# A change to a kernel

A Trainium2 kernel in raw Bass. Each change is traced through the code before it is run; then its result is given, and at the end why.

## The inputs

From the reference program:

~~~python
D_MODEL = 1024
BATCH = 1
SEQ = 256
DEPTH = 2
N_HEADS = 16
N_KV_HEADS = 4
HEAD_DIM = D_MODEL // N_HEADS
GROUP = N_HEADS // N_KV_HEADS
QKV_DIM = (N_HEADS + 2 * N_KV_HEADS) * HEAD_DIM
ROT_DIM = HEAD_DIM // 4
ROPE_THETA = 500000.0
MOBA_BLOCK = 256
MOBA_TOPK = 3
MOBA_QCHUNK = 16
SWA_WINDOW = 128
D_FF = 3584
N_EXPERTS = 8
TOP_K = 2
PLE_DIM = 256
LN_EPS = 1e-5
N_EVEN = (DEPTH + 1) // 2
N_ODD = DEPTH // 2
DN_HEADS = 4
DN_HEAD_DIM = 128
DN_WIDTH = DN_HEADS * DN_HEAD_DIM
DN_CONV = 4
DN_CHUNK = 64
SWA_HEADS = 8
SWA_HEAD_DIM = 64
SWA_WIDTH = SWA_HEADS * SWA_HEAD_DIM
DILATED_CONFIGS = ((128, 1), (512, 4), (2048, 16))
ATTN_BLOCK = 128
ROPE_DIM = SWA_HEAD_DIM // 4
D_MIX = DN_WIDTH + SWA_WIDTH
IN_SPLITS = (3 * DN_WIDTH, DN_WIDTH, DN_HEADS, DN_HEADS, SWA_WIDTH, SWA_WIDTH, SWA_WIDTH)
IN_WIDTH = sum(IN_SPLITS)
D_FF_2 = 2816
FFN_CONV = 3
NORM_EPS = 1e-6
_drawn_inputs = setup_inputs
def setup_inputs(seed=0):
    out = dict(first_inputs(seed))
    for name, value in second_inputs(seed + 1).items():
        if name != "x":
            out[name + "_2"] = value
    return out
def setup_inputs(seed=0):
    import zlib
    import numpy as np
    out = dict(_drawn_inputs(seed))
    spreads = {}
    factors = {'sinks': 5.671, 'post_ffn_norm_2': 3.32}
    for name, (base, spread) in spreads.items():
        noise = np.random.default_rng([zlib.crc32(name.encode()), seed]).standard_normal(out[name].shape)
        drawn = base * np.exp(spread * noise) if base else spread * noise
        out[name] = __import__('jax').numpy.asarray(drawn.astype(out[name].dtype))
    for name, factor in factors.items():
        out[name] = (out[name] * factor).astype(out[name].dtype)
    return out
~~~

## The kernel

This version passes the check below. Parts that the changes do not touch are left out, as marked.

~~~python
from contextlib import ExitStack
import numpy as np
import concourse.bass as bass
from concourse import mybir
F32R = mybir.dt.float32r
F32 = mybir.dt.float32
I32 = mybir.dt.int32
ALU = mybir.AluOpType
ACT = mybir.ActivationFunctionType
AXX = mybir.AxisListType.X
P = 128
S = 256
NT = S // P
DM = 1024
KC = DM // P
NHEAD = 16
# ... lines 17 to 19 left out
NE = 8
UNIT = 2048
RAW = 6
SPLIT = 3
# ... lines 24 to 50 left out
        same = (p // (2 * b)) == (f // (2 * b))
# ... lines 52 to 54 left out
def constants():
# ... lines 56 to 62 left out
    parts["iota"] = np.broadcast_to(np.arange(S)[None, :], (P, S))
# ... lines 64 to 67 left out
    ang = np.arange(S, dtype=np.float32)[:, None] * inv2[None, :]
# ... lines 69 to 73 left out
    at, cols, n = {}, [], 0
    for name, a in parts.items():
        a = np.asarray(a, dtype=np.float32)
        at[name] = (n, a.shape[1])
        n += a.shape[1]
        cols.append(a)
    return np.ascontiguousarray(np.concatenate(cols, axis=1)), at
class Plan:
    def __init__(self):
        self.value, self.per, self.in_loop, self.opens = {}, {}, set(), {}
class Events:
    def __init__(self, nc, ctx, plan, tag):
        self.nc, self.ctx, self.plan, self.tag = nc, ctx, plan, tag
        self.turn, self.marked, self.seen = None, None, 0
    def new(self, name, step=1):
        return Event(self, name, step)
    def loop(self, turn):
        return Turns(self, turn)
class Turns:
# ... lines 93 to 96 left out
    def __exit__(self, *_):
        ev = self.events
        for event, n in ev.marked.items():
            ev.plan.per[event.name] = n
            event.n += (NE - 1) * n
        ev.turn = ev.marked = None
class Event:
    counts = False
    def __init__(self, events, name, step):
        self.ev, self.name, self.step, self.n = events, events.tag + name, step, 0
        self.sem = events.ctx.enter_context(events.nc.semaphore(self.name)) if step else None
    def _turns(self):
        per = self.ev.plan.per.get(self.name, 0)
        return self.ev.turn * per if self.ev.turn is not None and per else 0
    def mark(self, *key):
        self.n += self.step or 1
        if self.ev.marked is not None:
            self.ev.marked[self] = self.ev.marked.get(self, 0) + (self.step or 1)
            self.ev.plan.in_loop.add((self.name, key))
        self.ev.plan.value[self.name, key] = self.n
        return self.sem, self.step
    def at(self, *key):
        v = self.ev.plan.value.get((self.name, key), 1)
        if self.counts:
            self.ev.seen = max(self.ev.seen, v + (self.ev.turn is None and (self.name, key) in self.ev.plan.in_loop)
                               * (NE - 1) * self.ev.plan.per.get(self.name, 0))
        if self.ev.turn is not None:
            return self.sem, v + self._turns()
        if (self.name, key) in self.ev.plan.in_loop:
            v += (NE - 1) * self.ev.plan.per.get(self.name, 0)
        return self.sem, v
    def last(self):
        return self.sem, self.n + self._turns()
class Groups(Event):
    counts = True
class Free(Event):
    def opened(self, groups):
        opens = self.ev.plan.opens.setdefault(self.name, [])
# ... lines 135 to 137 left out
        if self.ev.marked is not None:
            self.ev.marked[self] = self.ev.marked.get(self, 0) + 1
        opens.append((groups.n, self.n))
        return n, n + turns
    def mark(self, *key):
        use = 1
        for before, n in self.ev.plan.opens.get(self.name, ()):
            if before < self.ev.seen:
                use = max(use, n)
        self.ev.plan.value[self.name, key] = use
        if self.ev.marked is not None:
            self.ev.plan.in_loop.add((self.name, key))
        return self.sem, 1
def build_program(nc, A, plan, debug=None):
    cst_np, cst_at = constants()
    NC = cst_np.shape[1]
    with ExitStack() as ctx:
        def sb(name, shape, dt=F32):
            return ctx.enter_context(nc.sbuf_tensor(name, shape, dt))
        raw = sb("raw", [P, RAW, UNIT])
# ... lines 158 to 160 left out
        X = sb("X", [P, NT, DM])
        R = sb("R", [P, NT, DM])
        xT = [sb(f"xT_{part}", [P, KC, S], F32R) for part in ("hi", "lo")]
# ... lines 164 to 170 left out
        pos_i = sb("pos_i", [P, NT], I32)
# ... lines 172 to 192 left out
        Rf = R[:, :, :].rearrange("p t d -> p (t d)")
# ... lines 194 to 210 left out
        moe = carve(0, [("sel", (NT, P)), ("selg", (NT, P)), ("sgT", (S,)), ("sg", (2, 512)), ("h", (2, 512)),
# ... lines 212 to 233 left out
        sinks = sm(NHEAD)
# ... lines 235 to 241 left out
        flag_f = sm(1)
# ... lines 243 to 248 left out
        wr = sb("wr", [P, KC, NE])
        wba = sb("wba", [P, KC, 8])
        wr_s = [sb(f"wr_{part}", [P, KC, NE], F32R) for part in ("hi", "lo")]
# ... lines 252 to 256 left out
        def events(tag):
            ev = Events(nc, ctx, plan, tag)
# ... lines 259 to 263 left out
            E.dve = ev.new("dve_step")
            E.act = ev.new("act_step")
            E.loaded = [ev.new(f"loaded{s}", 16) for s in range(RAW)]
            E.hi = ev.new("hi_ready")
            E.lo = ev.new("lo_ready")
            return E
        M = events("")
        V = events("ovf_")
        for event in V.free + [V.groups]:
            event.n = 1
        ev = M.ev
        x_ready = ev.new("x_ready")
        params = ev.new("params_loaded", 16)
        consts = ev.new("consts_loaded", 16)
        vecs = [ev.new(f"vec_loaded{s}", 16) for s in range(VSLOTS)]
        vec_used = ev.new("vec_used")
        mask_in = ev.new("mask_loaded", 16)
        xs_ready = ev.new("xT_split")
        wsmall = ev.new("small_weights_split")
        stored = ev.new("stored", 16)
        probs, roped, maxed, exped = ev.new("probs"), ev.new("roped"), ev.new("maxed"), ev.new("exped")
        stats, rooted, prenorm, hidden = ev.new("stats"), ev.new("rooted"), ev.new("prenorm"), ev.new("hidden")
        member, decided, flag_done = ev.new("member"), ev.new("decided"), ev.new("flag_done")
        angles, angles_done = ev.new("angles"), ev.new("angles_done")
        squares, decay, normed, inverse, gated = (ev.new("squares"), ev.new("decay"), ev.new("normed"), ev.new("inverse"),
                                                  ev.new("gated"))
        def overflow_done():
            return V.free[3].at("ovf", "sc", 1, 1)
        def stream_order():
            for L in range(4):
                if L < 2:
                    yield from [(("qkv", L, i), "wu_qkv", (L, i)) for i in range(6)]
                    yield from [(("wo", L, i), "wu_o", (L, i)) for i in range(4)]
                else:
                    yield from [(("in", L, i), "wu_in", (L - 2, i)) for i in range(14)]
                    yield from [(("wo", L, i), "wu_out", (L - 2, i)) for i in range(4)]
                if L == 1:
                    yield (("experts",), None, None)
# ... lines 302 to 329 left out
        for key, arr, idx in stream_order():
            if key == ("experts",):
                expert_base = n
# ... lines 333 to 336 left out
        whole = {unit_at["pp", L] for L in range(2)}
        last_read = plan.value.setdefault("last_read", {})
        after = expert_base + NE * TURN
# ... lines 340 to 353 left out
        def index(key, base=None):
            return unit_at[key] if base is None else base + order.index(key)
        order = [k for k, _, _ in EXPERT]
        def unit(E, pe, key, base=None):
# ... lines 358 to 366 left out
        def split_hi(E, ac, i):
            src = wait_loaded(E, ac, i)
            back = i - SPLIT - (1 if any(i - SPLIT <= w < i for w in whole) else 0)
            if E is V and i < SPLIT:
                ac.wait_ge(E.groups.sem, 1 + E.ev.turn * plan.per.get("ovf_groups", 0))
            elif back >= 0:
                ac.wait_ge(*reader(E, back))
            nc.scalar.copy(w_hi[:, place(i), :], src).then_inc(*E.hi.mark("unit", i))
        def split_lo(E, ve, i):
            ve.wait_ge(*E.hi.at("unit", i))
            nc.vector.tensor_tensor(w_lo[:, place(i), :], raw[:, i % RAW, :], w_hi[:, place(i), :].bitcast(F32), ALU.subtract) \
                .then_inc(*E.lo.mark("unit", i))
        def ahead(E, split, eng, key, base=None):
# ... lines 380 to 382 left out
            j = i + SPLIT
            if E is V and j >= TURN:
                return
            if E is M and base is None and i < expert_base <= j:
# ... lines 387 to 391 left out
            if j < n_units:
                split(E, eng, j)
        n_units = n
        block = ctx.enter_context(nc.Block())
        @block.sync
        def _(sp):
            for key, arr, idx in stream_order():
                if key == ("experts",):
                    sp.wait_ge(*M.lo.at("unit", expert_base - 1))
                    sp.wait_ge(*flag_done.at())
                    r = sp.value_load(flag_i[0:1, 0:1], min_val=0, max_val=1)
                    with sp.If(r > 0):
                        with sp.Fori(0, NE) as e:
                            with V.ev.loop(e):
                                sp.wait_ge(V.groups.sem, e * plan.per.get("ovf_groups", 0) + 1)
                                for j, (ekey, earr, eidx) in enumerate(EXPERT):
                                    if j >= RAW:
                                        sp.wait_ge(*V.lo.at("unit", j - RAW))
                                    sp.dma_start(raw[:, j % RAW, :], A[earr][e, eidx[0], eidx[1]]) \
                                        .then_inc(*V.loaded[j % RAW].mark())
                        sp.wait_ge(*overflow_done())
                    with sp.Fori(0, NE) as e:
                        with ev.loop(e):
                            for j, (ekey, earr, eidx) in enumerate(EXPERT):
                                i = expert_base + j
                                sem, v = M.lo.at("unit", expert_base + (j - RAW) % TURN)
                                sp.wait_ge(sem, v - plan.per.get("lo_ready", 0) if j < RAW else v)
                                sp.dma_start(raw[:, i % RAW, :], A[earr][e, eidx[0], eidx[1]]) \
# ... lines 420 to 422 left out
                if i >= RAW:
                    old = i - RAW
                    if expert_base <= old < after:
                        old = expert_base + (old - expert_base) % TURN
                    sp.wait_ge(*(reader(M, old) if old in whole else M.lo.at("unit", key_of(old))))
                src = A[arr][idx] if len(idx) > 1 else A[arr][idx[0]]
                sp.dma_start(raw[:, i % RAW, :], src).then_inc(*M.loaded[i % RAW].mark())
            sp.wait_ge(*x_ready.at(3, "ffn", 1))
            sp.dma_start(A["out"].rearrange("(t p) d -> p t d", p=P), X[:, :, :]).then_inc(*stored.mark())
            sp.wait_ge(*stored.at())
        @block.gpsimd
        def _(gp):
            def load(*loads):
                for dst, src, key in loads:
                    gp.dma_start(dst, src).then_inc(*params.mark())
                for dst, src, key in loads:
                    plan.value[params.name, key] = params.n
            def load_vec(v):
                s = v % VSLOTS
                if v >= VSLOTS:
                    old = v - VSLOTS
                    if old % 2 == 0 or old > 8:
                        gp.wait_ge(*vec_used.at(old))
                    else:
                        gp.wait_ge(*x_ready.at(old // 4, "mix" if old % 4 == 1 else "ffn", 1))
                gp.dma_start(vec[:, s, :], A["vecs"][v]).then_inc(*vecs[s].mark())
            def load_mask(n):
                gp.dma_start(msk[:, :], A["masks"][n]).then_inc(*mask_in.mark())
            def load_layer(L):
                gp.wait_ge(*params.last())
                load((wba[:, :, :], A["wba"][L - 2], ("wba", L)), (cw[:, :, :], A["cw"][L - 2], ("cw", L)),
                     (fcw[:, :, :], A["fcw"][L - 2], ("fcw", L)), (prew[:, :, :], A["prew"][L - 2], ("prew", L)),
                     (onorm[:, :], A["onorm"][L - 2], ("onorm", L)))
            gp.dma_start(cst[:, :], A["cst"]).then_inc(*consts.mark())
            load((pos_i[:, :], A["positions"], ("pos",)), (sinks, A["sinks"], ("sinks",)),
                 (Rf, A["xT"].rearrange("p c n -> p (c n)"), ("xT",)),
                 (X[:, :, :], A["x"].rearrange("(t p) d -> p t d", p=P), ("X",)),
                 (alog, A["alog"], ("alog",)), (dtb, A["dtb"], ("dtb",)), (wr[:, :, :], A["wr"], ("wr",)))
            load_mask(0)
            load_vec(0)
            load_vec(1)
            for L in range(2):
                gp.wait_ge(*maxed.at(L, NHEAD - 1))
                load_mask(1 if L == 0 else 3)
                load_vec(4 * L + 2)
                load_vec(4 * L + 3)
                gp.wait_ge(*params.last())
                load((pT, A["pT"][L], ("pT", L)))
# ... lines 471 to 474 left out
            for L in (2, 3):
                gp.wait_ge(*inverse.at(L, LEVELS - 1, "LT", 1))
                load_mask(2)
                gp.wait_ge(*maxed.at(L, 7))
                load_vec(2 * L + 4)
                load_vec(2 * L + 5)
                if L == 2:
                    load_mask(3)
                    gp.wait_ge(*x_ready.at(2, "ffn", 1))
                    load_layer(3)
            if debug:
                k = 0
                for L, w in debug["dump"]:
                    gp.wait_ge(*x_ready.at(L, w, 1))
                    gp.dma_start(A["dbg"][k].rearrange("(t p) d -> p t d", p=P), X[:, :, :]).then_inc(*stored.mark("dbg", k))
                    k += 1
        @block.tensor
        def _(pe):
# ... lines 493 to 511 left out
            def part(name, L, units, n, lhs, b0, i, t):
# ... lines 513 to 518 left out
                last = (name, L, n, t) if i else ("unit",) + key
                if i or t:
                    mm.then_inc(*M.groups.mark(*last))
# ... lines 522 to 544 left out
            def attention(L, heads, kchunk, out0):
                def scores(h):
# ... lines 547 to 551 left out
                    nc.tensor.matmul(o[:, P:3 * P], q[:, P:S], k[:, :], start=True, stop=True) \
                        .then_inc(*M.groups.mark("sc", L, h))
# ... lines 554 to 592 left out
            def xT_ready(stage):
                for t in range(NT):
                    for g in range(2):
                        if stage[0] < 2:
                            pe.wait_ge(*M.free[2 * t + g].at("xT", stage, t, g))
                        else:
                            pe.wait_ge(*xs_ready.at(stage, t, g))
# ... lines 600 to 622 left out
            def router():
                pe.wait_ge(*wsmall.at("wr"))
# ... lines 625 to 632 left out
                nc.tensor.matmul(o[:, 0:NE], C("before"), memb[:, 0, :], start=True, stop=True)
                nc.tensor.matmul(o[:, NE:2 * NE], ones, memb[:, 0, :], start=True, stop=False)
                nc.tensor.matmul(o[:, NE:2 * NE], C("before"), memb[:, 1, :], start=False, stop=True)
# ... lines 636 to 650 left out
            def scatter(E, tag, which):
                for t in range(NT):
                    for nb in range(2):
                        o = open_bank(E, 2 * t + nb)
                        nc.tensor.matmul(o[:, :], moe["sgT"][:, t * P:(t + 1) * P], moe["ye"][:, nb * 512:(nb + 1) * 512],
                                         start=True, stop=True).then_inc(*E.groups.mark(tag, which, "sc", t, nb))
            def experts(E, tag, base):
# ... lines 658 to 718 left out
            def delta(L):
# ... lines 720 to 723 left out
                pe.wait_ge(*wsmall.at("wba", L))
# ... lines 725 to 770 left out
                for n in range(LEVELS):
                    for t in range(NT):
# ... lines 773 to 780 left out
                        mm.then_inc(*M.groups.mark("lv", L, n, "X", t))
# ... lines 782 to 785 left out
                    for t in range(NT):
                        pe.wait_ge(*M.free[t].at("lv", L, n, "X", t))
# ... lines 788 to 827 left out
                for h in range(DN_H):
                    mm = nc.tensor.matmul(o[:, h * P:(h + 1) * P], dn["cv"][:, h, P:S], dn["state"][:, h, :], start=True, stop=True)
# ... lines 830 to 835 left out
                for t in range(NT):
                    pe.wait_ge(*gated.at(L, t))
                    o = open_bank(M, t)
                    for h in range(DN_H):
                        mm = nc.tensor.transpose(o[:, h * P:(h + 1) * P], dn["o"][:, t * DN_H + h, :], ident)
                    mm.then_inc(*M.groups.mark("oT", L, t))
            pe.wait_ge(*consts.at())
            for L in range(2):
                if L == 0:
                    pe.wait_ge(*xs_ready.at("first"))
                else:
                    transposes((L, "in"), X, lambda t: x_ready.at(0, "ple", t))
                    xT_ready((L, "in"))
                linear("qkv", L, 3, xT)
                turn_qk(L, 8)
                attention(L, NHEAD, lambda h: h // 4, 0)
                for j in range(8):
                    pe.wait_ge(*M.free[2 + j % 2].at("pv", L, j))
                linear("wo", L, 2, aT)
                transposes((L, "mix"), X, lambda t: x_ready.at(L, "mix", t))
# ... lines 856 to 858 left out
                else:
# ... lines 860 to 862 left out
                    with pe.If(r > 0):
                        with pe.Fori(0, NE) as e:
                            with V.ev.loop(e):
                                experts(V, "ovf", 0)
                        pe.wait_ge(*overflow_done())
                    gather(M, "moe", "first")
                    gathered(M, "moe", "first")
                    pe.wait_ge(*M.dve.at("moe", "zeroed"))
                    with pe.Fori(0, NE) as e:
                        with ev.loop(e):
                            experts(M, "moe", expert_base)
                    scatter(M, "moe", "last")
                transposes((L, "ffn"), X, lambda t: x_ready.at(L, "ffn", t))
                xT_ready((L, "ffn"))
                linear("pg", L, 2, xT)
                u = wait_loaded(M, pe, unit_at["pp", L])
                pe.wait_ge(*params.at("pT", L))
# ... lines 880 to 906 left out
        def _(ac):
            def wait_self(E=M):
                ac.wait_ge(*E.act.last())
            def walk(*key):
                ahead(M, split_hi, ac, key)
            def copy_T(stage, L):
                for t in range(NT):
                    for g in range(2):
# ... lines 915 to 917 left out
                        else:
                            ac.wait_ge(*M.free[2 * t + g].at("xT", stage, t, g))
                            src = turned_in[:, 2 * t + g, :, :]
                        nc.scalar.copy(xT[0][:, 4 * g:4 * g + 4, t * P:(t + 1) * P], src) \
                            .then_inc(*M.act.mark("xT", stage, t, g))
# ... lines 923 to 941 left out
            def attention(L, heads, out0):
# ... lines 943 to 953 left out
                def turned(h):
# ... lines 955 to 957 left out
                    nc.scalar.copy(att["pt"][:, h % 2, :], bank[6 + h % 2][:, 0:384]).then_inc(*M.free[6 + h % 2].mark("pt", L, h))
                def out(j):
                    ac.wait_ge(*M.groups.at("pv", L, 2 * j + 1))
                    nc.scalar.copy(aT[0][:, out0 + j, :], bank[2 + j % 2][:, 0:S]).then_inc(*M.act.mark("aT", L, j))
# ... lines 962 to 1020 left out
            def experts(E, tag, base):
                def walk(*key):
                    ahead(E, split_hi, ac, key, base)
                if E is V:
                    for i in range(SPLIT):
                        split_hi(E, ac, i)
                    gathered(E, tag, "own")
                def silu(f):
                    b = 4 + 2 * (f % 2)
                    walk("gu", f, 0, 0)
                    ac.wait_ge(*E.groups.at(tag, "gu", f, 0))
                    if f >= 2:
                        ac.wait_ge(*E.free[b + 1].at(tag, "h", f - 2))
                    nc.scalar.activation(moe["sg"][:, f % 2, :], bank[b][:, :], ACT.Silu).then_inc(*E.free[b].mark(tag, "sg", f))
                    walk("gu", f, 0, 1)
                    walk("gu", f, 1, 0)
                    walk("gu", f, 1, 1)
                def turned(f):
                    ac.wait_ge(*E.groups.at(tag, "tr", f))
                    if f >= 2:
                        ac.wait_ge(*E.groups.at(tag, "dn", f - 2))
                    nc.scalar.copy(hTe[0][:, f % 2, :], bank[2 + f % 2][:, :]).then_inc(*E.act.mark(tag, "hTe", f))
                def down(f):
                    walk("dn", f, 0)
                    walk("dn", f, 1)
                silu(0)
                for f in range(EXP_STEPS):
                    if f + 1 < EXP_STEPS:
                        silu(f + 1)
                    turned(f)
                    if f == 0:
                        ac.wait_ge(*E.groups.at(tag, "tg"))
                        nc.scalar.copy(moe["sgT"], bank[3][:, 0:S]).then_inc(*E.free[3].mark(tag, "sgT"))
                    else:
                        down(f - 1)
                    if E is M and f == EXP_STEPS - 1:
                        gathered(E, tag, "next")
                down(EXP_STEPS - 1)
                ac.wait_ge(*E.groups.at(tag, "dn", EXP_STEPS - 1))
                nc.scalar.copy(moe["ye"][:, 0:512], bank[0][:, :]).then_inc(*E.free[0].mark(tag, "ye", 0))
            def delta(L):
                ac.wait_ge(*params.at("cw", L))
                nc.scalar.copy(wba_s[0][:, :, :], wba[:, :, :]).then_inc(*M.act.mark("wba", L))
# ... lines 1064 to 1075 left out
                nc.scalar.copy(ba.rearrange("p a b -> p (a b)"), bank[2][:, 0:16]).then_inc(*M.free[2].mark("ba", L))
# ... lines 1077 to 1088 left out
                nc.scalar.activation(gl, alog[:, L - 2:L - 1, :].to_broadcast([P, NT, DN_H]), ACT.Exp).then_inc(*M.act.mark("sp", L))
# ... lines 1090 to 1116 left out
                ac.wait_ge(*decay.at(L, "last"))
# ... lines 1118 to 1130 left out
                nc.scalar.copy(dn["u"][:, 0:DN_H, :].rearrange("p a b -> p (a b)"), bank[0][:, :]).then_inc(*M.free[0].mark("u", L, 0))
                ac.wait_ge(*M.groups.at("u", L, 1))
                nc.scalar.copy(dn["u"][:, DN_H:, :].rearrange("p a b -> p (a b)"), bank[1][:, :]).then_inc(*M.free[1].mark("u", L, 1))
                ac.wait_ge(*M.groups.at("wT", L))
                nc.scalar.copy(dn["wT"].rearrange("p a b -> p (a b)"), bank[2][:, :]).then_inc(*M.free[2].mark("wT", L))
                ac.wait_ge(*M.groups.at("state", L))
                nc.scalar.copy(dn["state"].rearrange("p a b -> p (a b)"), bank[3][:, :]).then_inc(*M.free[3].mark("state", L))
# ... lines 1138 to 1143 left out
                nc.scalar.activation(rn8, ss, ACT.Sqrt, bias=C("rms_eps"), scale=1.0 / P).then_inc(*M.act.mark("ort", L))
                for t in range(NT):
                    ac.wait_ge(*M.groups.at("oT", L, t))
                    nc.scalar.copy(aT[0][:, 0:4, t * P:(t + 1) * P], bank[t][:, :].rearrange("p (c n) -> p c n", n=P)) \
                        .then_inc(*M.act.mark("oT", L, t))
            M.ev.seen = V.ev.seen = 0
            ac.wait_ge(*consts.at())
            ac.wait_ge(*angles.at("sin"))
            nc.scalar.activation(sin1, red, ACT.Sin).then_inc(*angles_done.mark("sin"))
            ac.wait_ge(*angles.at("cos"))
            nc.scalar.activation(cos1, ang, ACT.Sin).then_inc(*angles_done.mark("cos"))
            ac.wait_ge(*params.at("sinks"))
            ac.wait_ge(*params.at("xT"))
            nc.scalar.copy(xT[0][:, :, :], Rf.rearrange("p (c n) -> p c n", n=S)).then_inc(*M.act.mark("xT", "first"))
            nc.scalar.copy(wr_s[0][:, :, :], wr[:, :, :]).then_inc(*M.act.mark("wr"))
            for i in range(SPLIT):
                split_hi(M, ac, i)
            for L in range(2):
                if L:
                    copy_T((L, "in"), L)
                qkv_out(L)
                copy_qkT(L, 8)
                attention(L, NHEAD, 0)
                for i in range(4):
                    walk("wo", L, i)
                root(L, "mix", mv[:, :, 1], 1.0, C("ln_eps"))
                copy_T((L, "mix"), L)
                if L == 0:
                    dense_act(0)
                else:
                    ac.wait_ge(*decided.at("m"))
                    nc.scalar.activation(w2, w2, ACT.Exp).then_inc(*M.act.mark("w2"))
                    ac.wait_ge(*flag_done.at())
                    r = ac.value_load(flag_i[0:1, 0:1], min_val=0, max_val=1)
                    with ac.If(r > 0):
                        with ac.Fori(0, NE) as e:
                            with V.ev.loop(e):
                                experts(V, "ovf", 0)
                        ac.wait_ge(*overflow_done())
                    for i in range(SPLIT):
                        split_hi(M, ac, expert_base + i)
                    gathered(M, "moe", "first")
                    with ac.Fori(0, NE) as e:
                        with ev.loop(e):
                            experts(M, "moe", expert_base)
# ... lines 1189 to 1197 left out
            for L in range(2, 4):
                sum_squares(L, "in", X, lambda t: x_ready.at(*((1, "ple", t) if L == 2 else (2, "ffn", t))))
# ... lines 1200 to 1206 left out
                for nb in range(2):
                    walk("wo", L, 2 * nb)
                    for t in range(NT):
                        b = (2 * nb + t) % 4
                        ac.wait_ge(*M.groups.at("wo", L, nb, t))
                        nc.scalar.copy(R[:, t, nb * 512:(nb + 1) * 512], bank[b][:, :]).then_inc(*M.free[b].mark("wo", L, nb, t))
# ... lines 1213 to 1217 left out
                for t in range(NT):
                    for nb in range(2):
                        b = 2 * t + nb
                        ac.wait_ge(*M.groups.at("down", L, FFN_STEPS[L] - 1))
                        nc.scalar.copy(R[:, t, nb * 512:(nb + 1) * 512], bank[b][:, :]).then_inc(*M.free[b].mark("y", L, t, nb))
                sum_squares(L, "ffn", R, lambda t: M.free[2 * t + 1].at("y", L, t, 1))
        @block.vector
        def _(ve):
            V_ = nc.vector
            def sync(E=M):
                ve.wait_ge(*E.dve.last())
            def step(ins, E=M, *key):
                ins.then_inc(*E.dve.mark(*key))
            def chain(ins, E=M, *key):
                step(ins, E, *key)
                sync(E)
            def walk(*key):
                ahead(M, split_lo, ve, key)
            def rest_T(stage, L):
                for t in range(NT):
                    for g in range(2):
                        ve.wait_ge(*M.groups.at("tx", stage, t, g))
                        ve.wait_ge(*M.act.at("xT", stage, t, g))
# ... lines 1241 to 1243 left out
                        if L < 2:
                            V_.tensor_tensor(dst, bank[2 * t + g][:, :].rearrange("p (c n) -> p c n", n=P), hi, ALU.subtract) \
                                .then_inc(*M.free[2 * t + g].mark("xT", stage, t, g))
                        else:
                            V_.tensor_tensor(dst, turned_in[:, 2 * t + g, :, :], hi, ALU.subtract) \
                                .then_inc(*xs_ready.mark(stage, t, g))
# ... lines 1250 to 1253 left out
            def rope(L, heads, cos, sin):
                for t in range(NT):
# ... lines 1256 to 1267 left out
                    last = V_.tensor_tensor(x2, tm[2], tm[3], ALU.add)
                    if L < 2:
# ... lines 1270 to 1272 left out
                        last = V_.tensor_copy(att["kd"][:, t, :, 1, :], k)
                    last.then_inc(*roped.mark(L, t))
                    ve.wait_ge(*roped.at(L, t))
            def attention(L, heads, out0):
                ve.wait_ge(mask_in.sem, 16 * (L + 1 if L < 2 else 2 * L))
                def scores(h):
                    i, b = h % 2, 4 + h % 2
                    ve.wait_ge(*M.groups.at("sc", L, h))
                    if h >= 2:
                        ve.wait_ge(*exped.at(L, h - 2))
                    V_.tensor_tensor(att["s"][:, i, :], bank[b][:, 0:384], msk[:, 0:384], ALU.add).then_inc(*M.free[b].mark("sc", L, h))
                    ve.wait_ge(*M.free[b].at("sc", L, h))
# ... lines 1285 to 1311 left out
            def layer_norm(L, which, v, take):
# ... lines 1313 to 1337 left out
                for t in range(NT):
                    V_.tensor_tensor(X[:, t, :], R[:, t, :], b, ALU.add).then_inc(*x_ready.mark(L, which, t))
            def post_norm(L, which, v):
# ... lines 1341 to 1350 left out
                for t in range(NT):
                    V_.tensor_tensor(X[:, t, :], X[:, t, :], R[:, t, :], ALU.add).then_inc(*x_ready.mark(L, which, t))
            def pre_norm(L, which, rt):
# ... lines 1354 to 1356 left out
                for t in range(NT):
                    V_.tensor_scalar(R[:, t, :], X[:, t, :], rstd[:, t:t + 1], None, ALU.mult).then_inc(*prenorm.mark(L, which, t))
                w = prew[:, 0 if which == "in" else 1, :]
                ve.wait_ge(*params.at("prew", L))
                for t in range(NT):
                    for g in range(2):
                        ve.wait_ge(*M.groups.at("tx", (L, which), t, g))
                        V_.tensor_tensor(turned_in[:, 2 * t + g, :, :],
                                         bank[2 * t + g][:, :].rearrange("p (c n) -> p c n", n=P),
                                         w[:, 4 * g:4 * g + 4].unsqueeze(2).to_broadcast([P, 4, P]), ALU.mult) \
                            .then_inc(*M.free[2 * t + g].mark("xT", (L, which), t, g))
# ... lines 1368 to 1416 left out
            def route():
# ... lines 1418 to 1433 left out
                V_.tensor_tensor(w2, m2, m1, ALU.subtract).then_inc(*decided.mark("m"))
# ... lines 1435 to 1442 left out
                r = bank[2][:, 0:2 * NE].rearrange("p (a b) -> p a b", b=NE)
                chain(V_.memset(posx, 0.0))
                chain(V_.scalar_tensor_tensor(posx[:, :, 0:NE], r, 1.0, memb, ALU.add, ALU.mult))
                chain(V_.tensor_scalar(posx, posx, -1.0, None, ALU.add))
                V_.tensor_reduce(flag_f, bank[2][:, 2 * NE:3 * NE], AXX, ALU.max).then_inc(*M.free[2].mark("ranks"))
                ve.wait_ge(*M.free[2].at("ranks"))
                chain(V_.tensor_scalar(flag_f, flag_f, float(P) + 0.5, None, ALU.is_gt))
                V_.tensor_copy(flag_i[:, :], flag_f).then_inc(*flag_done.mark())
                ve.wait_ge(*flag_done.at())
                for t in range(NT):
                    step(V_.tensor_scalar(R[:, t, :], X[:, t, :], ALPHA, None, ALU.mult))
                sync()
            def select(E, tag, which, e, tile):
                chain(V_.tensor_copy(pcol, posx[:, :, e]), E)
                for t in range(NT):
                    step(V_.tensor_scalar(moe["sel"][:, t, :], C("iota", tile * P, (tile + 1) * P), pcol[:, t:t + 1], None,
                                          ALU.is_equal), E, tag, which, "sel")
            def rest_x(E, tag, which):
                for g in range(2):
                    ve.wait_ge(*E.groups.at(tag, which, "ga", g))
                    ve.wait_ge(*E.act.at(tag, which, "xe", g))
                    V_.tensor_tensor(xe[1][:, 4 * g:4 * g + 4, :], bank[2 + g][:, :].rearrange("p (c n) -> p c n", n=P),
                                     xe[0][:, 4 * g:4 * g + 4, :].bitcast(F32), ALU.subtract) \
                        .then_inc(*E.free[2 + g].mark(tag, which, "xe", g))
            def add_rows(E, tag, which):
                for t in range(NT):
                    for nb in range(2):
                        ve.wait_ge(*E.groups.at(tag, which, "sc", t, nb))
                        r = R[:, t, nb * 512:(nb + 1) * 512]
                        V_.tensor_tensor(r, r, bank[2 * t + nb][:, :], ALU.add).then_inc(*E.free[2 * t + nb].mark(tag, which, "sc", t, nb))
                for t in range(NT):
                    for nb in range(2):
                        ve.wait_ge(*E.free[2 * t + nb].at(tag, which, "sc", t, nb))
            def experts(E, tag, base, e, tile):
# ... lines 1477 to 1479 left out
                    select(E, tag, "own", e, tile)
# ... lines 1481 to 1523 left out
                V_.tensor_copy(moe["ye"][:, 512:1024], bank[1][:, :]).then_inc(*E.free[1].mark(tag, "ye", 1))
                if E is V:
                    add_rows(E, tag, "own")
            def delta(L):
                ve.wait_ge(*M.act.at("wba", L))
                V_.tensor_tensor(wba_s[1][:, :, :], wba[:, :, :], wba_s[0][:, :, :].bitcast(F32), ALU.subtract) \
                    .then_inc(*wsmall.mark("wba", L))
# ... lines 1531 to 1552 left out
                ve.wait_ge(*M.act.at("sp", L))
# ... lines 1554 to 1575 left out
                for t in range(NT):
                    ve.wait_ge(*M.groups.at("grow", L, t))
                    gr = bank[t][:, :].rearrange("p (h n) -> p h n", n=P)
                    if t == 0:
                        V_.tensor_tensor(kdsc, gr[:, :, P - 1], ngc[:, 0, :], ALU.add).then_inc(*decay.mark(L, "last"))
# ... lines 1581 to 1591 left out
                for t in range(NT):
                    ve.wait_ge(*M.groups.at("kn", L, t))
                    for h in range(DN_H):
                        dst, sc = (dn["kdec"], kdsc) if t == 0 else (dn["kbg"], bexp)
# ... lines 1596 to 1610 left out
                for n in range(LEVELS):
# ... lines 1612 to 1616 left out
                    for t in range(NT):
                        ve.wait_ge(*M.groups.at("lv", L, n, "X", t))
                        px = bank[t][:, :].rearrange("p (h n) -> p h n", n=P)
                        idb = ident.unsqueeze(1).to_broadcast([P, DN_H, P])
                        if n == 0:
                            step(V_.tensor_tensor(dn["DT"][:, half[t], :], idb, dn["LT"][:, half[t], :], ALU.subtract))
                            V_.tensor_tensor(dn["D"][:, half[t], :], idb, px, ALU.subtract).then_inc(*M.free[t].mark("lv", L, n, "X", t))
                            ve.wait_ge(*M.free[t].at("lv", L, n, "X", t))
                            sync()
                        else:
                            V_.tensor_copy(dn["Xl"][:, half[t], :], px).then_inc(*M.free[t].mark("lv", L, n, "X", t))
# ... lines 1628 to 1631 left out
                    for t in range(NT):
                        for which, b, dst in (("D", 2 + t, dn["D"]), ("DT", 4 + t, dn["DT"])):
# ... lines 1634 to 1636 left out
                            V_.tensor_tensor(dst[:, half[t], :], dst[:, half[t], :], bank[b][:, :].rearrange("p (h n) -> p h n", n=P),
                                             ALU.subtract).then_inc(*M.free[b].mark("lv", L, n, which, t))
# ... lines 1639 to 1643 left out
                V_.tensor_tensor(dn["vn"].rearrange("p a b -> p (a b)"), dn["u"][:, DN_H:, :].rearrange("p a b -> p (a b)"),
                                 bank[5][:, :], ALU.subtract).then_inc(*M.free[5].mark("ws", L))
# ... lines 1646 to 1655 left out
                ve.wait_ge(*params.at("onorm", L))
# ... lines 1657 to 1665 left out
                for t in range(NT):
                    ve.wait_ge(*M.groups.at("oT", L, t))
                    ve.wait_ge(*M.act.at("oT", L, t))
                    V_.tensor_tensor(aT[1][:, 0:4, t * P:(t + 1) * P], bank[t][:, :].rearrange("p (c n) -> p c n", n=P),
                                     aT[0][:, 0:4, t * P:(t + 1) * P].bitcast(F32), ALU.subtract) \
                        .then_inc(*M.free[t].mark("oT", L, t))
            M.ev.seen = V.ev.seen = 0
            ve.wait_ge(*consts.at())
            ve.wait_ge(*params.at("pos"))
            chain(V_.tensor_copy(pos_f, pos_i[:, :]))
            for t in range(NT):
                step(V_.tensor_scalar(ang[:, t, :], C("inv"), pos_f[:, t:t + 1], None, ALU.mult))
            sync()
            chain(V_.tensor_scalar(rnd, ang, float(1.0 / (2 * np.pi)), MAGIC, ALU.mult, ALU.add))
            chain(V_.tensor_scalar(rnd, rnd, -MAGIC, None, ALU.add))
            c1 = 6.28125
            c2 = float(np.float32(np.round((2 * np.pi - c1) * 2 ** 20) / 2 ** 20))
            c3 = float(2 * np.pi - c1 - c2)
# ... lines 1684 to 1689 left out
            chain(V_.tensor_scalar(ang, ang, float(np.pi / 2), None, ALU.add))
            chain(V_.tensor_scalar(rnd, ang, float(np.pi), float(2 * np.pi), ALU.is_gt, ALU.mult))
            chain(V_.tensor_tensor(ang, ang, rnd, ALU.subtract))
            V_.tensor_scalar(ang, ang, PI, -PI, ALU.min, ALU.max).then_inc(*angles.mark("cos"))
            ve.wait_ge(*params.at("sinks"))
            chain(V_.tensor_scalar(nsink, sinks, -1.0, None, ALU.mult))
            ve.wait_ge(*angles_done.at("cos"))
            ve.wait_ge(*M.act.at("xT", "first"))
            V_.tensor_tensor(xT[1][:, :, :], Rf.rearrange("p (c n) -> p c n", n=S), xT[0][:, :, :].bitcast(F32), ALU.subtract) \
                .then_inc(*xs_ready.mark("first"))
            ve.wait_ge(*M.act.at("wr"))
            V_.tensor_tensor(wr_s[1][:, :, :], wr[:, :, :], wr_s[0][:, :, :].bitcast(F32), ALU.subtract).then_inc(*wsmall.mark("wr"))
            for i in range(SPLIT):
                split_lo(M, ve, i)
            for L in range(2):
                if L:
                    rest_T((L, "in"), L)
                for i in range(6):
                    walk("qkv", L, i)
                rope(L, 20, cos1, sin1)
                attention(L, NHEAD, 0)
                def take_wo(t):
                    if L == 0:
                        ve.wait_ge(*params.at("X"))
                    for nb in range(2):
# ... lines 1715 to 1719 left out
                        V_.scalar_tensor_tensor(R[:, t, nb * 512:(nb + 1) * 512], X[:, t, nb * 512:(nb + 1) * 512], ALPHA,
# ... lines 1721 to 1724 left out
                def take_y(t):
                    for nb in range(2):
                        b = 2 * t + nb
                        ve.wait_ge(*M.groups.at("down", 0, FFN_STEPS[0] - 1))
                        V_.scalar_tensor_tensor(R[:, t, nb * 512:(nb + 1) * 512], X[:, t, nb * 512:(nb + 1) * 512], ALPHA,
                                                bank[b][:, :], ALU.mult, ALU.add).then_inc(*M.free[b].mark("y", L, t, nb))
                        ve.wait_ge(*M.free[b].at("y", L, t, nb))
                if L == 0:
                    dense_dve(0)
                    layer_norm(L, "ffn", 4 * L + 2, take_y)
                else:
                    route()
                    r = ve.value_load(flag_i[0:1, 0:1], min_val=0, max_val=1)
                    with ve.If(r > 0):
                        for n, event in enumerate(V.free + [V.groups]):
                            V_.memset(tick[:, n:n + 1], 0.0).then_inc(event.sem, 1)
                        with ve.Fori(0, NE) as e:
                            with V.ev.loop(e):
                                experts(V, "ovf", 0, e, 1)
                    select(M, "moe", "first", 0, 0)
                    for i in range(SPLIT):
                        split_lo(M, ve, expert_base + i)
                    rest_x(M, "moe", "first")
                    V_.memset(moe["ye"], 0.0)
                    step(V_.memset(moe["sgT"], 0.0), M, "moe", "zeroed")
                    with ve.Fori(0, NE) as e:
                        with ev.loop(e):
                            experts(M, "moe", expert_base, e, 0)
                    add_rows(M, "moe", "last")
                    layer_norm(L, "ffn", 4 * L + 2, lambda t: None)
                rest_T((L, "ffn"), L)
                for i in range(4):
                    walk("pg", L, i)
                for nb in range(2):
# ... lines 1759 to 1765 left out
                for t in range(NT):
                    for nb in range(2):
                        x = X[:, t, nb * 512:(nb + 1) * 512]
# ... lines 1769 to 1821 left out
    for L in range(2):
        rowsv += [np32("ln_mix_g")[L], np32("ln_mix_b")[L], np32("ln_ffn_g")[L], np32("ln_ffn_b")[L]]
    for L in range(2):
# ... lines 1825 to 1839 left out
    up = np32("ffn_up_2")
# ... lines 1841 to 1850 left out
def kernel(_debug=None, **inputs):
# ... lines 1852 to 1854 left out
    plan = Plan()
    for _ in range(2):
        plan.opens.clear()
        nc = bacc.Bacc("TRN2", target_bir_lowering=False, num_devices=1)
        aps = {n: nc.dram_tensor(f"in_{n}", list(v.shape), mybir.dt.from_np(v.dtype), kind="ExternalInput").ap()
               for n, v in arrays.items()}
        aps["out"] = nc.dram_tensor("out_x", list(_OUT), F32, kind="ExternalOutput").ap()
        if _debug:
            aps["dbg"] = nc.dram_tensor("dbg", [len(_debug["dump"]), S, DM], F32, kind="ExternalOutput").ap()
        build_program(nc, aps, plan, _debug)
    r = run_bass_kernel_spmd(nc, [{f"in_{n}": v for n, v in arrays.items()}], core_ids=[0])
    if _debug:
        return r
    return r.results[0]["out_x"].reshape(1, S, DM)
~~~

## The check

Each version is built for the chip and then run in the instruction-level simulator with its race detector on. The run must end, and the outputs must be finite and agree with the reference within bounds. A version can fail by a data race, a semaphore race, a deadlock, NaN or inf, wrong values, a read of memory that it has not written, or a refusal by the build. The simulator fills memory that was never written with NaN and refuses most reads of bytes that still belong to an earlier tile.

## Change 1, to the kernel above

~~~diff
--- before.py
+++ after.py
@@ -80,7 +80,7 @@
     return np.ascontiguousarray(np.concatenate(cols, axis=1)), at
 class Plan:
     def __init__(self):
-        self.value, self.per, self.in_loop, self.opens = {}, {}, set(), {}
+        self.value, self.per, self.in_loop, self.opens, self.counted = {}, {}, set(), {}, False
 class Events:
     def __init__(self, nc, ctx, plan, tag):
         self.nc, self.ctx, self.plan, self.tag = nc, ctx, plan, tag
@@ -116,7 +116,8 @@
         self.ev.plan.value[self.name, key] = self.n
         return self.sem, self.step
     def at(self, *key):
-        v = self.ev.plan.value.get((self.name, key), 1)
+        value = self.ev.plan.value
+        v = value[self.name, key] if self.ev.plan.counted else value.get((self.name, key), 1)
         if self.counts:
             self.ev.seen = max(self.ev.seen, v + (self.ev.turn is None and (self.name, key) in self.ev.plan.in_loop)
                                * (NE - 1) * self.ev.plan.per.get(self.name, 0))
@@ -278,6 +279,7 @@
         vecs = [ev.new(f"vec_loaded{s}", 16) for s in range(VSLOTS)]
         vec_used = ev.new("vec_used")
         mask_in = ev.new("mask_loaded", 16)
+        first_x = ev.new("x_turned_loaded", 16)
         xs_ready = ev.new("xT_split")
         wsmall = ev.new("small_weights_split")
         stored = ev.new("stored", 16)
@@ -288,7 +290,7 @@
         squares, decay, normed, inverse, gated = (ev.new("squares"), ev.new("decay"), ev.new("normed"), ev.new("inverse"),
                                                   ev.new("gated"))
         def overflow_done():
-            return V.free[3].at("ovf", "sc", 1, 1)
+            return V.free[3].at("ovf", "own", "sc", 1, 1)
         def stream_order():
             for L in range(4):
                 if L < 2:
@@ -395,6 +397,7 @@
         block = ctx.enter_context(nc.Block())
         @block.sync
         def _(sp):
+            sp.dma_start(Rf, A["xT"].rearrange("p c n -> p (c n)")).then_inc(*first_x.mark())
             for key, arr, idx in stream_order():
                 if key == ("experts",):
                     sp.wait_ge(*M.lo.at("unit", expert_base - 1))
@@ -454,11 +457,11 @@
                      (fcw[:, :, :], A["fcw"][L - 2], ("fcw", L)), (prew[:, :, :], A["prew"][L - 2], ("prew", L)),
                      (onorm[:, :], A["onorm"][L - 2], ("onorm", L)))
             gp.dma_start(cst[:, :], A["cst"]).then_inc(*consts.mark())
-            load((pos_i[:, :], A["positions"], ("pos",)), (sinks, A["sinks"], ("sinks",)),
-                 (Rf, A["xT"].rearrange("p c n -> p (c n)"), ("xT",)),
-                 (X[:, :, :], A["x"].rearrange("(t p) d -> p t d", p=P), ("X",)),
+            load((pos_i[:, :], A["positions"], ("pos",)), (sinks, A["sinks"], ("sinks",)))
+            load_mask(0)
+            gp.wait_ge(*params.last())
+            load((X[:, :, :], A["x"].rearrange("(t p) d -> p t d", p=P), ("X",)),
                  (alog, A["alog"], ("alog",)), (dtb, A["dtb"], ("dtb",)), (wr[:, :, :], A["wr"], ("wr",)))
-            load_mask(0)
             load_vec(0)
             load_vec(1)
             for L in range(2):
@@ -839,7 +842,6 @@
                     for h in range(DN_H):
                         mm = nc.tensor.transpose(o[:, h * P:(h + 1) * P], dn["o"][:, t * DN_H + h, :], ident)
                     mm.then_inc(*M.groups.mark("oT", L, t))
-            pe.wait_ge(*consts.at())
             for L in range(2):
                 if L == 0:
                     pe.wait_ge(*xs_ready.at("first"))
@@ -847,6 +849,8 @@
                     transposes((L, "in"), X, lambda t: x_ready.at(0, "ple", t))
                     xT_ready((L, "in"))
                 linear("qkv", L, 3, xT)
+                if L == 0:
+                    pe.wait_ge(*consts.at())
                 turn_qk(L, 8)
                 attention(L, NHEAD, lambda h: h // 4, 0)
                 for j in range(8):
@@ -1147,17 +1151,16 @@
                     nc.scalar.copy(aT[0][:, 0:4, t * P:(t + 1) * P], bank[t][:, :].rearrange("p (c n) -> p c n", n=P)) \
                         .then_inc(*M.act.mark("oT", L, t))
             M.ev.seen = V.ev.seen = 0
+            ac.wait_ge(*first_x.at())
+            nc.scalar.copy(xT[0][:, :, :], Rf.rearrange("p (c n) -> p c n", n=S)).then_inc(*M.act.mark("xT", "first"))
+            for i in range(SPLIT):
+                split_hi(M, ac, i)
             ac.wait_ge(*consts.at())
             ac.wait_ge(*angles.at("sin"))
             nc.scalar.activation(sin1, red, ACT.Sin).then_inc(*angles_done.mark("sin"))
             ac.wait_ge(*angles.at("cos"))
             nc.scalar.activation(cos1, ang, ACT.Sin).then_inc(*angles_done.mark("cos"))
             ac.wait_ge(*params.at("sinks"))
-            ac.wait_ge(*params.at("xT"))
-            nc.scalar.copy(xT[0][:, :, :], Rf.rearrange("p (c n) -> p c n", n=S)).then_inc(*M.act.mark("xT", "first"))
-            nc.scalar.copy(wr_s[0][:, :, :], wr[:, :, :]).then_inc(*M.act.mark("wr"))
-            for i in range(SPLIT):
-                split_hi(M, ac, i)
             for L in range(2):
                 if L:
                     copy_T((L, "in"), L)
@@ -1171,6 +1174,8 @@
                 if L == 0:
                     dense_act(0)
                 else:
+                    ac.wait_ge(*params.at("wr"))
+                    nc.scalar.copy(wr_s[0][:, :, :], wr[:, :, :]).then_inc(*M.act.mark("wr"))
                     ac.wait_ge(*decided.at("m"))
                     nc.scalar.activation(w2, w2, ACT.Exp).then_inc(*M.act.mark("w2"))
                     ac.wait_ge(*flag_done.at())
@@ -1670,6 +1675,11 @@
                                      aT[0][:, 0:4, t * P:(t + 1) * P].bitcast(F32), ALU.subtract) \
                         .then_inc(*M.free[t].mark("oT", L, t))
             M.ev.seen = V.ev.seen = 0
+            ve.wait_ge(*M.act.at("xT", "first"))
+            V_.tensor_tensor(xT[1][:, :, :], Rf.rearrange("p (c n) -> p c n", n=S), xT[0][:, :, :].bitcast(F32), ALU.subtract) \
+                .then_inc(*xs_ready.mark("first"))
+            for i in range(SPLIT):
+                split_lo(M, ve, i)
             ve.wait_ge(*consts.at())
             ve.wait_ge(*params.at("pos"))
             chain(V_.tensor_copy(pos_f, pos_i[:, :]))
@@ -1694,13 +1704,6 @@
             ve.wait_ge(*params.at("sinks"))
             chain(V_.tensor_scalar(nsink, sinks, -1.0, None, ALU.mult))
             ve.wait_ge(*angles_done.at("cos"))
-            ve.wait_ge(*M.act.at("xT", "first"))
-            V_.tensor_tensor(xT[1][:, :, :], Rf.rearrange("p (c n) -> p c n", n=S), xT[0][:, :, :].bitcast(F32), ALU.subtract) \
-                .then_inc(*xs_ready.mark("first"))
-            ve.wait_ge(*M.act.at("wr"))
-            V_.tensor_tensor(wr_s[1][:, :, :], wr[:, :, :], wr_s[0][:, :, :].bitcast(F32), ALU.subtract).then_inc(*wsmall.mark("wr"))
-            for i in range(SPLIT):
-                split_lo(M, ve, i)
             for L in range(2):
                 if L:
                     rest_T((L, "in"), L)
@@ -1729,6 +1732,9 @@
                         V_.scalar_tensor_tensor(R[:, t, nb * 512:(nb + 1) * 512], X[:, t, nb * 512:(nb + 1) * 512], ALPHA,
                                                 bank[b][:, :], ALU.mult, ALU.add).then_inc(*M.free[b].mark("y", L, t, nb))
                         ve.wait_ge(*M.free[b].at("y", L, t, nb))
+                if L == 1:
+                    ve.wait_ge(*M.act.at("wr"))
+                    V_.tensor_tensor(wr_s[1][:, :, :], wr[:, :, :], wr_s[0][:, :, :].bitcast(F32), ALU.subtract).then_inc(*wsmall.mark("wr"))
                 if L == 0:
                     dense_dve(0)
                     layer_norm(L, "ffn", 4 * L + 2, take_y)
@@ -1862,6 +1868,7 @@
         if _debug:
             aps["dbg"] = nc.dram_tensor("dbg", [len(_debug["dump"]), S, DM], F32, kind="ExternalOutput").ap()
         build_program(nc, aps, plan, _debug)
+        plan.counted = True
     r = run_bass_kernel_spmd(nc, [{f"in_{n}": v for n, v in arrays.items()}], core_ids=[0])
     if _debug:
         return r
~~~

### Trace

1. The diff, hunk by hunk.
- `Plan` gains `counted`. It is False during the first build, and `plan.counted = True` follows each build.
- `Event.at` uses `value[self.name, key]` once `counted` is set, where it previously defaulted to 1.
- A new event `first_x` (`x_turned_loaded`, step 16) adds one semaphore.
- `overflow_done` asks for key `("ovf", "own", "sc", 1, 1)`.
- The SP queue starts with the DMA of `A["xT"]` into `Rf`, counted on `first_x`.
- The Pool queue drops that load, splits the parameter batch into 2 and 4 loads with `gp.wait_ge(*params.last())` between, and moves `load_mask(0)` ahead of the second batch.
- TensorE waits for `consts` after the L = 0 `linear("qkv", ...)`.
- ScalarE copies `xT[0]` and splits units 0 to 2 before the angles. Its `wr` copy moves to L = 1.
- VectorE writes `xT[1]` and splits units 0 to 2 before the angles. Its `wr` residue moves to L = 1.

2. Can strict lookup raise in the second build? The first build fills `plan.value`. `plan.opens.clear()` clears only the opens, so names marked late are present when the SP block looks them up. `first_x.mark()` and `first_x.at()` share the empty key. `params.at("xT")` is removed along with its load. Remaining printed keys have marks: `"pos"`, `"sinks"`, `"X"`, `"wr"`, `flag_done` with no key, `("moe", "zeroed")`, `("sc", L, h)` and `("oT", L, t)`. The old overflow key had no mark, since `add_rows` writes `mark(tag, which, "sc", t, nb)`; the new key has `which` = "own", matching `add_rows(E, tag, "own")`. Keys inside omitted lines, such as `key_of` and `reader`, cannot be checked here. No printed lookup is left without a mark.

3. Can the stricter overflow wait hang? `V.free[3]` starts at n = 1, and VectorE's `memset(tick...)` raises the semaphore by 1. Each open of the bank appends the incremented n. With per opens of bank 3 in a turn, the scatter at t = 1, nb = 1 is bank 2*1 + 1 = 3, the last printed open in the turn, so the recorded use is 1 + per. Outside the loop `at` adds (NE - 1) * per, giving 1 + 8 * per. The semaphore has 1 from the tick and per releases in each of 8 turns: the first turn ends at 1 + per, the middle one (e = 4) at 1 + 5 * per, the last at 1 + 8 * per. The wait is reachable, and the last `add_rows` meets it. VectorE does not call `overflow_done()`, and its own wait for that count in `add_rows` comes after its own increment, so no circle arises; if `r` is 0, all three `overflow_done()` waits are skipped.

4. Does the new SP load race with a user of R? SP writes `Rf` first. ScalarE waits `first_x.at()` = 16 before `nc.scalar.copy(xT[0]...)`, which marks `M.act` at 1. VectorE waits that mark and then reads `Rf` and `xT[0]`. DMA to ScalarE to VectorE is therefore a chain of completion waits. The DMA skill page says that only the full 16 means the data has landed; `first_x` has a single DMA, so 16 cannot be made up from another load. Later writes of R shown on VectorE follow its wait for ScalarE's read.

5. Do angle temporaries suffer from the earlier `Rf` use? Formerly VectorE waited for the whole batch, `Rf` included, wrote `ang` and `rnd`, and only afterwards read `Rf`; a shared byte would have destroyed the input. `xT`'s halves are tensors of their own by `sb`. The declarations of `w_hi` and `w_lo` are left out, so their separation from the angle buffers is not visible. The moved copies take no operand from `cst`.

6. Parameter counts. The first batch has `pos` and `sinks`: 2 * 16 = 32, and both keys hold 32. Pool waits for 32 before starting X, alog, dtb and wr, so none of these can fill the earlier count. The second batch ends at 96, which all four keys hold. The next use, `load((pT...))`, is preceded by `params.last()` = 96. Mask order is unchanged, one mask at 16 for L = 0, so `16 * (L + 1 ...)` holds.

7. Who lost an implied wait? Previously `params.at("pos")` covered all seven loads. X is read in `take_wo` after `params.at("X")` = 96 on VectorE. That also covers `wr` and `dtb` for any later VectorE use. ScalarE reads `alog` only at L = 2 and 3, after passing `params.at("wr")` = 96 at L = 1 and `params.at("cw", L)`. The separation closes on those waits.

8. Startup order for a deadlock. ScalarE: wait `first_x`, copy, split 0, 1, 2, then wait `consts` and `angles.at("sin")`. VectorE: wait the copy, write `xT[1]`, split 0, 1, 2 after `hi`, then compute the angles. Each wait points at something already passed by the other engine. `split_hi` for i = 0 to 2 gives back = -3 to -1 (or lower), so it has no reader wait. SP loads slots 0 to 5 without waits. TensorE can begin qkv on units 0 to 2; unit 3 comes from the later walks, which do not need TensorE to pass `consts`. The Pool wait for 32 depends on its own DMAs.

9. TensorE before `consts`: does `linear` read `cst`? The shown call takes `xT` and streamed units; its body is left out. `turn_qk`, which needs turning, comes after the relocated wait. Operands `xT` are guarded by `xs_ready.at("first")`.

10. The move of `wr` to L = 1. ScalarE, after `copy_T((1, "mix"))`, waits 96, copies `wr_s[0]` and marks act. VectorE waits that mark before `route()`, writes `wr_s[1]` and marks `wsmall` to 1; TensorE's router waits on `wsmall.at("wr")`. ScalarE only afterwards waits `decided`, which `route` supplies. For L < 2 `copy_T` needs the transposes, whose inputs are `x_ready` from VectorE's mix norm, placed earlier. The precise place of `rest_T((L, "mix"))` is left out, but `copy_T` uses four separate banks. No cycle is visible. `wsmall` still counts `wr` before both `wba` marks. The fp32 copy to F32R and VectorE subtract keep the same SBUF operands as before.

11. Weighing. No printed line yields a race, a hang or a missing key. Omitted lookups under the strict mode and the body of `linear` are the remaining risk. The riskiest new access is ScalarE's early read of `Rf`, closed by `ac.wait_ge(*first_x.at())`. The forecast is that the version passes.

Verdict before the run: it passes the check (chance of passing: 87 in 100).

### Result

The version passed the check.

## Why change 1 passed

A near version failed with a data race:

~~~text
RaceCondition: Single-core race (core 0)
WRITE(raw) without proper synchronization with prior op WRITE(raw) that updates ovf_loaded1 to 896, but this WRITE only waited on ovf_loaded1 >= 880. Both are SDMA packets (numbered per (queue, engine) ring, over the whole run, in the order their producers registered them): prior is packets on HWDGE queue of SP (qSPDynamicHW) engines 0,1,2,3,4,5,6,7,8,9,10,11,12,13,14,15 (#398 on engine 0); current is packets on HWDGE queue of SP (qSPDynamicHW) engines 0,1,2,3,4,5,6,7,8,9,10,11,12,13,14,15 (#403 on engine 0): same ring (engine 0), but no packet from #398 up to (not including) #403 carries DMB  [cut]
[cut]
~~~

From that version to this one (the hunks that bear on the fault; 13 others are left out):

~~~diff
--- before.py
+++ after.py
@@ -81,5 +81,5 @@
 class Plan:
     def __init__(self):
-        self.value, self.per, self.in_loop, self.opens = {}, {}, set(), {}
+        self.value, self.per, self.in_loop, self.opens, self.counted = {}, {}, set(), {}, False
 class Events:
     def __init__(self, nc, ctx, plan, tag):
@@ -117,5 +117,6 @@
         return self.sem, self.step
     def at(self, *key):
-        v = self.ev.plan.value.get((self.name, key), 1)
+        value = self.ev.plan.value
+        v = value[self.name, key] if self.ev.plan.counted else value.get((self.name, key), 1)
         if self.counts:
             self.ev.seen = max(self.ev.seen, v + (self.ev.turn is None and (self.name, key) in self.ev.plan.in_loop)
@@ -289,5 +291,5 @@
                                                   ev.new("gated"))
         def overflow_done():
-            return V.free[3].at("ovf", "sc", 1, 1)
+            return V.free[3].at("ovf", "own", "sc", 1, 1)
         def stream_order():
             for L in range(4):
@@ -1447,5 +1452,5 @@
                 V_.tensor_reduce(flag_f, bank[2][:, 2 * NE:3 * NE], AXX, ALU.max).then_inc(*M.free[2].mark("ranks"))
                 ve.wait_ge(*M.free[2].at("ranks"))
-                chain(V_.tensor_scalar(flag_f, flag_f, -1.0, None, ALU.is_gt))
+                chain(V_.tensor_scalar(flag_f, flag_f, float(P) + 0.5, None, ALU.is_gt))
                 V_.tensor_copy(flag_i[:, :], flag_f).then_inc(*flag_done.mark())
                 ve.wait_ge(*flag_done.at())
@@ -1863,4 +1869,5 @@
             aps["dbg"] = nc.dram_tensor("dbg", [len(_debug["dump"]), S, DM], F32, kind="ExternalOutput").ap()
         build_program(nc, aps, plan, _debug)
+        plan.counted = True
     r = run_bass_kernel_spmd(nc, [{f"in_{n}": v for n, v in arrays.items()}], core_ids=[0])
     if _debug:
~~~

The easiest place to break is the hand-over from overflow experts to the main stream. After the overflow loop, SP's next loads reuse `raw`. Their first waits, on `M.lo`, concern units from before the overflow; only `sp.wait_ge(*overflow_done())` covers the last overflow loads, which no wait inside the loop reaches.

The near version asked for `("ovf", "sc", 1, 1)`, a key nobody marks: `add_rows` marks `("ovf", "own", "sc", 1, 1)`. The lookup fell back to 1, and VectorE's `tick` memset already supplies 1, so the wait held back nothing. Its threshold `-1.0` sent the run through the overflow branch.

The message fits: 896 = 56 * 16 is the last of 7 loads per turn on `ovf_loaded1` over 8 turns, and 880 covers only 55. Since 896 is that semaphore's last count, the unordered write is a load issued after the overflow loop, where the main expert loads come first. The rule, from the message and the DMA page of the Trainium skill, is that a shared ring does not order two DMA writes of the same bytes; a completion wait must.

Here the key has `"own"`, so the wait is 1 + 8 * per, reached after the last `add_rows`, which follows every overflow load. Strict lookup makes an unmarked key an error in the second build. The kernel before change 1 had the same bad key, reached only when a count exceeds `float(P) + 0.5`. Whether the passing run took that branch is not shown, so the threshold change alone could also have kept the message away.

On a chip. No chip run of this version is shown, and a pass in the simulator leaves that open.

The trace in hindsight. The forecast was right. Steps 2 and 3 bear on the near version's fault: the old key "had no mark", and the new wait of 1 + 8 * per is reachable. Neither step says what the old key allowed, and step 11 ranks the early `Rf` read as riskiest, though the near run broke at the overflow wait. Step 3 rested on the left-out part of `opened`; step 5 on the left-out `w_hi` and `w_lo` declarations; step 9 on the body of `linear`; step 10 on the place of `rest_T`. The pass settles the missing-key doubt of step 2, since the second build ran strictly, and the startup and `wr` order under the simulator. It does not show the overflow wait exercised.

To carry over. When an event lookup has a default, match each waited key, component by component, against the keys that are marked, above all in a branch that the test inputs may skip. A default that an initial increment already meets is no wait.
